# A change to a kernel

A Trainium2 kernel in raw Bass. Each change is traced through the code before it is run; then its result is given, and at the end why.

## The inputs

From the reference program:

~~~python
D_MODEL = 1024
BATCH = 1
SEQ = 256
DEPTH = 2
N_MIXERS = 2
N_POOL_LAYERS = (DEPTH + 1) // 2
N_ATTN_LAYERS = DEPTH // 2
POOL_WINDOWS = (2, 4, 8, 16)
N_POOL_GROUPS = len(POOL_WINDOWS)
POOL_GROUP_DIM = D_MODEL // N_POOL_GROUPS
HEAD_DIM = 64
N_Q_HEADS = D_MODEL // HEAD_DIM
N_KV_HEADS = 4
GQA_GROUP = N_Q_HEADS // N_KV_HEADS
WINDOW = 128
BLOCK = 128
ROPE_THETA = 500000.0
ROT_DIM = HEAD_DIM // 4
D_FF = 2816
LN_EPS = 1e-5
DEEPNORM_ALPHA = (2 * DEPTH) ** 0.25
DEEPNORM_BETA = (8 * DEPTH) ** -0.25
NEG_INF = -1e30
kernel_name = "hybrid_pool_swa_sink_macaron_deepnorm"
_drawn_inputs = setup_inputs
def setup_inputs(seed: int = 0) -> dict:
    key = jax.random.key(seed)
    ks = jax.random.split(key, 16)
    f32 = jnp.float32
    D, F = D_MODEL, D_FF
    QKV = (N_Q_HEADS + 2 * N_KV_HEADS) * HEAD_DIM
    x = jax.random.normal(ks[0], (BATCH, SEQ, D), f32)
    offs = jax.random.randint(ks[1], (BATCH, 1), 0, 1024, dtype=jnp.int32)
    positions = jnp.arange(SEQ, dtype=jnp.int32)[None, :] + offs
    ln_g = 1.0 + 0.02 * jax.random.normal(ks[2], (DEPTH, 3, D), f32)
    ln_b = 0.02 * jax.random.normal(ks[3], (DEPTH, 3, D), f32)
    ffn_w_gate = jax.random.normal(ks[4], (DEPTH, 2, D, F), f32) * D ** -0.5
    ffn_w_up = jax.random.normal(ks[5], (DEPTH, 2, D, F), f32) * D ** -0.5
    ffn_w_down = jax.random.normal(ks[6], (DEPTH, 2, F, D), f32) * (F ** -0.5 * DEEPNORM_BETA)
    pool_w = jax.random.normal(ks[7], (N_POOL_LAYERS, N_POOL_GROUPS, POOL_GROUP_DIM, POOL_GROUP_DIM), f32) * (POOL_GROUP_DIM ** -0.5 * DEEPNORM_BETA)
    pool_b = 0.01 * jax.random.normal(ks[8], (N_POOL_LAYERS, D), f32)
    pool_scale = 1.0 + 0.1 * jax.random.normal(ks[9], (N_POOL_LAYERS, D), f32)
    attn_w_qkv = jax.random.normal(ks[10], (N_ATTN_LAYERS, D, QKV), f32) * D ** -0.5
    attn_b_qkv = 0.01 * jax.random.normal(ks[11], (N_ATTN_LAYERS, QKV), f32)
    attn_sinks = 0.5 * jax.random.normal(ks[12], (N_ATTN_LAYERS, N_Q_HEADS), f32)
    attn_w_o = jax.random.normal(ks[13], (N_ATTN_LAYERS, N_Q_HEADS * HEAD_DIM, D), f32) * ((N_Q_HEADS * HEAD_DIM) ** -0.5 * DEEPNORM_BETA)
    attn_b_o = 0.01 * jax.random.normal(ks[14], (N_ATTN_LAYERS, D), f32)
    return {"x": x, "positions": positions, "ln_g": ln_g, "ln_b": ln_b,
            "ffn_w_gate": ffn_w_gate, "ffn_w_up": ffn_w_up, "ffn_w_down": ffn_w_down,
            "pool_w": pool_w, "pool_b": pool_b, "pool_scale": pool_scale,
            "attn_w_qkv": attn_w_qkv, "attn_b_qkv": attn_b_qkv, "attn_sinks": attn_sinks,
            "attn_w_o": attn_w_o, "attn_b_o": attn_b_o}
def setup_inputs(seed=0):
    import zlib
    import numpy as np
    out = dict(_drawn_inputs(seed))
    spreads = {}
    factors = {'pool_b': 8.0, 'attn_b_qkv': 8.0, 'attn_sinks': 8.0, 'attn_b_o': 8.0}
    for name, (base, spread) in spreads.items():
        noise = np.random.default_rng([zlib.crc32(name.encode()), seed]).standard_normal(out[name].shape)
        drawn = base * np.exp(spread * noise) if base else spread * noise
        out[name] = __import__('jax').numpy.asarray(drawn.astype(out[name].dtype))
    for name, factor in factors.items():
        out[name] = (out[name] * factor).astype(out[name].dtype)
    return out
~~~

## The kernel

This version passes the check below. Parts that the changes do not touch are left out, as marked.

~~~python
import math
from contextlib import ExitStack
import numpy as np
import concourse.bass as bass
from concourse import mybir
P = 128
D = 1024
S = 256
F = 2816
KT = D // P
TT = S // P
UNITS = F // P
# ... lines 13 to 15 left out
NKV = 4
ROT = 16
HALF = ROT // 2
THETA = 500000.0
WINDOWS = (2, 4, 8, 16)
GC = D // len(WINDOWS)
ALPHA = 4.0 ** 0.25
EPS = 1e-5
SCALE = HD ** -0.5
NEG = -1e30
LAST = 3
QKV_UNITS = 6
POOL_UNITS = 2
WO_UNITS = 8
RAW_UNITS = 2
DIRECT = (0, 1, UNITS - 1)
WIDE = UNITS - len(DIRECT)
G0 = [0, UNITS, 2 * UNITS, 3 * UNITS + QKV_UNITS]
D0 = [0, UNITS + POOL_UNITS, 2 * UNITS + POOL_UNITS, 3 * UNITS + POOL_UNITS + WO_UNITS]
G_QKV = 3 * UNITS
D_POOL = UNITS
D_WO = 3 * UNITS + POOL_UNITS
X0 = [-2, UNITS - 4, 2 * UNITS - 6, 3 * UNITS - 8 + QKV_UNITS]
X_QKV = 3 * (UNITS - RAW_UNITS)
G_SLOTS = 2
D_SLOTS = 4
T_EVENT = {1: 1, 2: 2, 3: 3, 4: 4}
FFN_NORM = [0, 2, 3, 5]
FFN_EVENT = [0, 1, 2, 4]
QKV_EVENT = 3
def trunk_kernel(nc, x, positions, ln_g, ln_b, w_gate, w_up, w_down, pool_w, pool_b, pool_scale,
# ... lines 47 to 53 left out
    with ExitStack() as ctx:
        def sb(name, shape, dt=f32):
            return ctx.enter_context(nc.sbuf_tensor(name, shape, dt))
        def sem(name):
            return ctx.enter_context(nc.semaphore(name))
        raw_g = sb("raw_g", [P, 2, 2, 2048])
        raw_d = sb("raw_d", [P, 2, 2, 1024])
        g_hi = sb("g_hi", [P, G_SLOTS, 2048], f32r)
        g_lo = sb("g_lo", [P, G_SLOTS, 2048], f32r)
        d_hi = sb("d_hi", [P, D_SLOTS, 1024], f32r)
        d_lo = sb("d_lo", [P, D_SLOTS, 1024], f32r)
        xT = sb("xT", [P, KT, 2, S], f32r)
        xT_hi, xT_lo = xT[:, :, 0, :], xT[:, :, 1, :]
# ... lines 67 to 81 stand in the diff
        mhalf = sb("mhalf", [P, 1])
        pos_i = sb("pos_i", [P, TT], i32)
        ang = sb("ang", [P, 8, TT, HALF])
# ... lines 85 to 92 left out
        kd = xf[:, 0].rearrange("p k s -> p (k s)").rearrange("p (t g e d) -> p t g e d", t=TT, g=NKV, e=2)
# ... lines 94 to 96 left out
        ps = ctx.enter_context(nc.psum_tensor("ps", [P, 8, 512], f32))
        ACC = [[ps[:, 2 * t + h, :] for h in range(2)] for t in range(TT)]
        WORK = 4
        g_in = [sem("g_in0"), sem("g_in1")]
        unit0_in = [sem("unit0_gate_in"), sem("unit0_up_in"), sem("unit0_down_in")]
        d_in = [sem("d_in0"), sem("d_in1")]
        g_hi_done = sem("g_hi_done")
        g_lo_done = sem("g_lo_done")
        d_hi_done = sem("d_hi_done")
        d_lo_done = sem("d_lo_done")
        d_scaled = sem("d_scaled")
# ... lines 108 to 111 left out
        silu_done = sem("silu_done")
        hf_done = sem("hf_done")
        h_hi_done = sem("h_hi_done")
# ... lines 115 to 121 stand in the diff
        xf_lo_done = sem("xf_lo_done")
# ... lines 123 to 134 stand in the diff
        gb_in = sem("gb_in")
        aux_in = sem("aux_in")
# ... lines 137 to 144 stand in the diff
        order = sem("dve_order")
        qkv_done = sem("qkv_done")
        qkv_sb = sem("qkv_sb")
# ... lines 148 to 162 left out
        y_done = sem("y_done")
# ... lines 164 to 173 left out
        def g_half(buf, X, half):
            return buf[:, X % G_SLOTS, half * 1024:(half + 1) * 1024].rearrange("p (k f) -> p k f", k=KT)
        def split_unit(f, u):
# ... lines 177 to 182 stand in the diff
        block = ctx.enter_context(nc.Block())
        @block.sync
        def _(sp):
# ... lines 186 to 244 left out
            for t in range(TT):
                for h in range(2):
                    sp.wait_ge(y_done, 2 * t + h + 1)
                    sp.dma_start(out[0, t * P:(t + 1) * P, 512 * h:512 * (h + 1)], xn[:, t, 512 * h:512 * (h + 1)]).then_inc(out_done, 16)
            sp.wait_ge(out_done, 64)
        @block.gpsimd
        def _(gp):
            for j in range(HALF):
                gp.memset(invf[:, j:j + 1], float(np.float32(THETA) ** np.float32(-2.0 * j / ROT)))
            gp.memset(mhalf[:, :], -0.5).then_inc(consts, 1)
            gp.memset(kT[:, :, :, :], 0.0).then_inc(kz_done, 1)
            gp.wait_ge(g_used, 4)
# ... lines 257 to 309 stand in the diff
        def attention_act(act, g_split, d_split):
            def wo_split(k):
                d_split(D_WO + k)
            def duplicate(t):
                act.wait_ge(qkv_sb, t + 1)
                act.activation(kd[:, t, :, 1, :], kd[:, t, :, 0, :], ACT.Copy)
                act.activation(vd[:, t, :, 1, :], vd[:, t, :, 0, :], ACT.Copy).then_inc(dup_done, 1)
            def transposed(c, t):
                act.wait_ge(qkT_ps, 2 * c + t + 1)
                bank = ps[:, (2 if c == 2 else WORK + 2) + t, :].rearrange("p (a s) -> p a s", a=4)
# ... lines 320 to 326 left out
            def diag(i):
                g, n = TASKS[i]
                if n == 1:
                    act.wait_ge(s_done, i + 1)
                    after(act, pT_ps, i - 1)
                    act.activation(sc[i % 2][:, :, :], two_banks[:, :, P:2 * P], ACT.Copy).then_inc(diag_done, 1)
            def exps(i):
                act.wait_ge(m_done, i + 1)
                for h in range(4):
                    act.activation(sc[i % 2][:, h, :], sc[i % 2][:, h, :], ACT.Exp, bias=sm[:, i % 2, 1, h:h + 1],
                                   scale=SCALE, accum_out=sm[:, i % 2, 3, h:h + 1])
                act.activation(sm[:, i % 2, 4, :], sm[:, i % 2, 2, :], ACT.Exp).then_inc(e_done, 1)
            def pT_copy(i):
# ... lines 340 to 346 stand in the diff
                act.wait_ge(oT_ps, i + 1)
                bank = ps[:, WORK + 3, :].rearrange("p (a e q) -> p a e q", a=2, e=2)
                act.activation(xT_hi[0:HD, 2 * g:2 * g + 2, n * P:(n + 1) * P], bank[0:HD, :, 0, :], ACT.Copy)
                act.activation(xT_hi[HD:P, 2 * g:2 * g + 2, n * P:(n + 1) * P], bank[HD:P, :, 1, :], ACT.Copy).then_inc(oT_hi_done, 1)
# ... lines 351 to 378 left out
        def _(act):
            def g_split(f, u, it=0, halves=(0, 1)):
                X, G, src = split_unit(f, u)
                if halves[0] == 0:
                    act.wait_ge(g_in[(G // 2) % 2], 32 * (G // 4 + 1) + 32 * it)
                    after(act, g_used, (G0[f] + u - 3 if f is not None and u < 4 else G - 1) + 4 * it)
                for half in halves:
                    act.activation(g_half(g_hi, X, half), src(G, half), ACT.Copy).then_inc(g_hi_done, 1)
            def d_split(E, it=0):
                if E == 0:
                    act.wait_ge(unit0_in[2], 16)
                else:
                    act.wait_ge(d_in[(E // 2) % 2], 32 * (E // 4 + 1) + 32 * it)
                after(act, d_used, E - D_SLOTS + 1 + 4 * it)
                act.activation(d_hi[:, E % D_SLOTS, :], raw_d[:, (E // 2) % 2, E % 2, :], ACT.Copy).then_inc(d_hi_done, 1)
# ... lines 394 to 408 left out
            def unit(f, u, it=0):
                ahead = (f, u + 2, it) if 1 <= u < UNITS - 2 else (None, 0) if f == 2 and u == UNITS - 2 else None
                if u not in DIRECT:
                    low_of(f, u, it)
                if ahead and u not in DIRECT:
                    g_split(*ahead, halves=(0,))
                    silu_of(f, u, it)
                    g_split(*ahead, halves=(1,))
                else:
                    silu_of(f, u, it)
                    if ahead:
                        g_split(*ahead)
                h_hi_of(f, u, it)
                if f == 0 and u == 0:
                    g_split(0, RAW_UNITS)
                if u + 1 < UNITS:
# ... lines 425 to 450 stand in the diff
            act.wait_ge(consts, 1)
            act.activation(sm[:, 0, 0, 0:1], mhalf[:, :], ACT.Silu)
            channel_major(0)
            for f in range(FFNS):
# ... lines 455 to 466 left out
                if f == 0:
                    for k in range(POOL_UNITS):
                        act.wait_ge(d_scaled, k + 1)
# ... lines 470 to 478 stand in the diff
                    g_split(2, RAW_UNITS)
                    channel_major(2)
                if f == 2:
                    g_split(None, 1)
                    channel_major(QKV_EVENT)
                    attention_act(act, g_split, d_split)
# ... lines 485 to 491 stand in the diff
                grid = 2.0 ** (9 + 11 * i)
                part = math.floor(turn * grid) / grid if i < 3 else float(np.float32(turn))
                parts.append(part)
# ... lines 495 to 514 left out
        def attention_dve(dve, link, note, g_split, d_split):
# ... lines 516 to 523 left out
            def chunk(c, t):
                dve.wait_ge(qkv_done, 2 * c + t + 1)
                src = ps[:, (2 * c + t) % 4, :]
                if c == 0:
                    as_heads = lambda v: v.rearrange("p (g d) -> p g d", g=NKV)
                    dve.tensor_tensor(vd[:, t, :, 0, :], as_heads(src[:, 256:512]), as_heads(aux[:, 1280:1536]), ALU.add)
                    v, heads = kd[:, t, :, 0, :], NKV
# ... lines 531 to 540 stand in the diff
                rotate(v, tmp[:, 0], tmp[:, 1], heads, t).then_inc(qkv_sb, 1)
            def scores(i):
                g, n = TASKS[i]
                s = sc[i % 2]
                if n == 0:
                    dve.wait_ge(s_done, i + 1)
                    after(dve, pT_ps, i - 1)
                    ins = dve.tensor_tensor(s[:, :, :], ps[:, WORK, :].rearrange("p (h j) -> p h j", h=4),
# ... lines 549 to 611 left out
        def _(dve):
# ... lines 613 to 617 left out
            def link(ins):
                dve.wait_ge(order, note(ins))
            def g_split(f, u, it=0, halves=(0, 1)):
# ... lines 621 to 628 stand in the diff
                dve.tensor_tensor(d_lo[:, E % D_SLOTS, :], raw_d[:, (E // 2) % 2, E % 2, :], d_hi[:, E % D_SLOTS, :].bitcast(f32), ALU.subtract).then_inc(d_lo_done, 1)
            def gate_up_sum(f, u, it=0):
                dve.wait_ge(low_done, WIDE * f + u - RAW_UNITS + 1 + 4 * it)
                both = ps[:, WORK + 2 * (u % 2):WORK + 2 * (u % 2) + 2, :]
                dve.tensor_tensor(gu[:, u % 2, :, :], both[:, :, 0:S], gu[:, u % 2, :, :], ALU.add).then_inc(gu_done, 1)
            def h_of(f, u, it=0):
                dve.wait_ge(silu_done, UNITS * f + u + 1 + 4 * it)
                up = unit_bank(u, 1)[:, 0:S] if u in DIRECT else gu[:, u % 2, 1, :]
                dve.tensor_tensor(hf[:, u % 2, :], gu[:, u % 2, 0, :], up, ALU.mult).then_inc(hf_done, 1)
            def h_lo_of(f, u, it=0):
                dve.wait_ge(h_hi_done, UNITS * f + u + 1 + 4 * it)
                slot = (D0[f] + u) % D_SLOTS
                dve.tensor_tensor(hT_lo[:, slot, :], hf[:, u % 2, :], hT_hi[:, slot, :].bitcast(f32), ALU.subtract).then_inc(h_lo_done, 1)
            def unit(f, u, it=0):
                ahead = (f, u + 2, it) if 1 <= u < UNITS - 2 else (None, 0) if f == 2 and u == UNITS - 2 else None
                if u not in DIRECT:
                    gate_up_sum(f, u, it)
                    if ahead:
                        g_split(*ahead, halves=(0,))
                    h_of(f, u, it)
                    if ahead:
                        g_split(*ahead, halves=(1,))
                else:
                    h_of(f, u, it)
                    if ahead:
                        g_split(*ahead)
                h_lo_of(f, u, it)
                if f == 0 and u == 0:
# ... lines 657 to 774 stand in the diff
            for t in range(TT):
                for c in range(KT // 2):
                    for k in (2 * c, 2 * c + 1):
                        b = band[:, k // 2, :]
                        o = ps[:, WORK + c, (k % 2) * S:(k % 2 + 1) * S]
                        if k % 4 == 0:
                            pe.wait_ge(xn_done, 2 * t + k // 4 + 1)
                        if t == 0:
                            last = pe.matmul(o, xn[:, 0, k * P:(k + 1) * P], b[:, 0:S], start=k % 2 == 0, stop=False)
# ... lines 784 to 789 left out
            for t in range(TT):
                for g in range(len(WINDOWS)):
                    for j in range(2):
                        k, E = 2 * g + j, D_POOL + j
                        if t == 0:
                            pe.wait_ge(u_lo_done, g + 1)
                            if g == 0:
                                pe.wait_ge(d_lo_done, E + 1)
                        tok = slice(t * P, (t + 1) * P)
                        w_hi, w_lo = (b[:, E % D_SLOTS, g * GC:(g + 1) * GC] for b in (d_hi, d_lo))
                        last = three(ACC[t][g // 2][:, (g % 2) * GC:(g % 2 + 1) * GC], xT_hi[:, k, tok], xT_lo[:, k, tok],
# ... lines 801 to 807 stand in the diff
                X = X_QKV + 2 * c + half
                bank = ps[:, (2 * c + t) % 4, :]
                tok = slice(t * P, (t + 1) * P)
                if part != 1:
                    if c == 0:
                        pe.wait_ge(x_hi_done, 4 * e + 2 * t + half + 1)
                    if c == 2 and half == 0:
                        pe.wait_ge(qkv_sb, t + 1)
                    for j in range(4):
                        if t == 0 and j % 2 == 0:
                            pe.wait_ge(g_lo_done, 2 * X + j // 2 + 1)
                        w_hi, w_lo = (b[:, X % G_SLOTS, 512 * j:512 * (j + 1)] for b in (g_hi, g_lo))
                        k = 4 * half + j
                        ins = pe.matmul(bank, xT_hi[:, k, tok], w_hi, start=k == 0, stop=False)
                        if j == 0 and (used or d_counted):
                            ins.then_inc(d_used if d_counted else g_used, 1)
                        pe.matmul(bank, xT_hi[:, k, tok], w_lo, start=False, stop=False)
                if part != 0:
                    if c == 0:
                        pe.wait_ge(x_lo_done, 4 * e + 2 * t + half + 1)
                    for j in range(4):
                        k = 4 * half + j
                        last = pe.matmul(bank, xT_lo[:, k, tok], g_hi[:, X % G_SLOTS, 512 * j:512 * (j + 1)], start=False, stop=k == KT - 1)
                    return last
# ... lines 832 to 843 stand in the diff
                last.then_inc(qkT_ps, 1)
            def scores(i):
                g, n = TASKS[i]
                if i == 0:
                    pe.wait_ge(hf_done, 3 * UNITS)
# ... lines 849 to 864 left out
            def values(i):
# ... lines 866 to 874 left out
                if n == 1:
                    ins = pe.matmul(o, v[0], prev, start=True, stop=False)
# ... lines 877 to 896 stand in the diff
            qkv(1, 0, 1).then_inc(g_used, 1)
            qkv(1, 1, 0).then_inc(qkv_done, 1)
            to_channels(0, 0)
            qkv(1, 1, 1).then_inc(qkv_done, 1)
# ... lines 901 to 905 left out
            qkv(2, 0, 1).then_inc(g_used, 1)
            for i in range(len(TASKS)):
# ... lines 908 to 915 left out
                if i < 2:
                    qkv(2, 1, i).then_inc(qkv_done, 1)
                elif i < 7:
                    wo(i - 2, (0, 1) if i < 6 else (0,))
# ... lines 920 to 929 stand in the diff
            def three(out_, l_hi, l_lo, r_hi, r_lo, start, stop):
                pe.matmul(out_, l_hi, r_hi, start=start, stop=False)
# ... lines 932 to 948 stand in the diff
                if u == 0:
                    pe.wait_ge(unit0_in[m], 16)
                elif m == 0:
                    pe.wait_ge(g_in[0], 32)
                for k in range(KT):
                    last = pe.matmul(unit_bank(u, m)[:, 0:S], raw_unit(u, m)[:, k, :],
                                     xf[:, :, k, :], start=k == 0, stop=k == KT - 1)
                if m == 1:
                    last.then_inc(g_used, 1)
            def gate_up(f, u, it=0):
                X = X0[f] + u
                pe.wait_ge(g_lo_done, 2 * X + 2 + 8 * it)
# ... lines 961 to 968 stand in the diff
                            last = three(bank[:, 0:S], w_hi, w_lo, xT_hi[:, k, :], xT_lo[:, k, :], k == 0, k == KT - 1)
                            continue
                        if k == 0:
                            pe.matmul(bank, w_hi, xT[:, k, :, :], start=True, stop=False)
                        last = pe.matmul(bank[:, S:2 * S], w_lo, xT_hi[:, k, :], start=False, stop=False)
# ... lines 974 to 1004 stand in the diff
            pe.wait_ge(ident_in, 16)
            for f in range(FFNS):
                e = FFN_EVENT[f]
# ... lines 1008 to 1015 left out
                else:
                    gate_up_raw(f, 0, 0)
                    gate_up_raw(f, 1, 0, (0,))
                    transposes(e, 1)
# ... lines 1020 to 1031 stand in the diff
                        gate_up(f, u, it)
                        ffn_down(f, u - 1, it=it)
                last_u = UNITS - 4
                gate_up(f, last_u)
                ffn_down(f, last_u - 1)
# ... lines 1037 to 1055 stand in the diff
    full = np.zeros((4, S, S), np.float64)
    for g, win in enumerate(WINDOWS):
        for s in range(S):
            lo = max(s + 1 - win, 0)
# ... lines 1060 to 1080 left out
~~~

## The check

Each version is built for the chip and then run in the instruction-level simulator with its race detector on. The run must end, and the outputs must be finite and agree with the reference within bounds. A version can fail by a data race, a semaphore race, a deadlock, NaN or inf, wrong values, a read of memory that it has not written, or a refusal by the build. The simulator fills memory that was never written with NaN and refuses most reads of bytes that still belong to an earlier tile.

## Change 1, to the kernel above

~~~diff
--- before.py
+++ after.py
@@ -67,15 +67,13 @@
         hT_hi = sb("hT_hi", [P, D_SLOTS, S], f32r)
         hT_lo = sb("hT_lo", [P, D_SLOTS, S], f32r)
         xn = sb("xn", [P, TT, D])
-        ax = sb("ax", [P, TT, D])
+        q_sb = sb("q_sb", [P, TT, D])
         xf = sb("xf", [P, TT, KT, P])
         gu = sb("gu", [P, 2, 2, S])
         hf = sb("hf", [P, 2, S])
         gb = sb("gb", [P, 2, D])
         aux = sb("aux", [P, 2560])
         cst = sb("cst", [P, 4, P])
-        lnT = sb("lnT", [P, 2, 6, KT])
-        lnrow = ax[0:6 * KT, 1, 0:2 * P].rearrange("p (a c) -> p a c", a=2)
         stats = sb("stats", [P, 2, 6])
         mv = sb("mv", [P, 2, 2])
         rstd = sb("rstd", [P, 2, 2])
@@ -115,7 +113,7 @@
         h_lo_done = sem("h_lo_done")
         acc_done = sem("acc_done")
         stat_done = sem("stat_done")
-        var_done = sem("var_done")
+        cen_done = sem("cen_done")
         rstd_done = sem("rstd_done")
         xn_done = sem("xn_done")
         tr_done = sem("tr_done")
@@ -123,12 +121,10 @@
         xf_up_done = sem("xf_up_done")
         x_hi_done = sem("x_hi_done")
         x_lo_done = sem("x_lo_done")
-        ax_done = sem("ax_done")
+        res_done = sem("res_done")
         u_done = sem("u_done")
         u_hi_done = sem("u_hi_done")
         u_lo_done = sem("u_lo_done")
-        res_step = sem("res_step")
-        bs_done = sem("bs_done")
         x_in = [sem("x_in0"), sem("x_in1")]
         small_in = sem("small_in")
         band_in = sem("band_in")
@@ -137,8 +133,6 @@
         ident_in = sem("ident_in")
         cst_in = sem("cst_in")
         consts = sem("consts")
-        lnT_ps = sem("lnT_ps")
-        lnT_done = sem("lnT_done")
         kz_done = sem("kz_done")
         ang_done = sem("ang_done")
         sin_done = sem("sin_done")
@@ -177,6 +171,8 @@
             return (X_QKV + u, G_QKV + u, raw_qkv) if f is None else (X0[f] + u, G0[f] + u, raw_unit)
         def unit_bank(u, m):
             return ps[:, WORK + 2 * (u % 2) + m, :]
+        def x_bank(e, t, q):
+            return ps[:, WORK + 2 * t + q, :] if e == QKV_EVENT else ACC[t][q]
         two_banks = ps[:, WORK:WORK + 2, :].rearrange("p b (h j) -> p (b h) j", h=2)
         rtmp = xf[:, 1, 0:2, :].rearrange("p a (h j) -> p a h j", h=8)
         prevT = xf[:, 1, 2:3, :]
@@ -257,53 +253,21 @@
             gp.dma_start(band[:, :, :], bands.rearrange("g p c -> p g c")).then_inc(band_in, 16)
             gp.dma_start(aux[:, 0:D], pool_scale[0:1, :].to_broadcast([P, D])).then_inc(aux_in, 16)
             gp.dma_start(aux[:, D:2 * D], pool_b[0:1, :].to_broadcast([P, D])).then_inc(aux_in, 16)
-            gp.wait_ge(aux_in, 32)
-            gp.tensor_tensor(aux[:, D:2 * D], aux[:, D:2 * D], aux[:, 0:D], ALU.mult).then_inc(bs_done, 1)
-            def residual_mult(n, t):
-                gp.wait_ge(xn_done, 4 * n + 2 * t + 2)
-                gp.tensor_tensor(ax[:, t, :], xn[:, t, :], gb[:, 0, :], ALU.mult).then_inc(res_step, 1)
-            def residual_add(step, t):
-                gp.wait_ge(res_step, step + 3 + t)
-                gp.tensor_tensor(ax[:, t, :], ax[:, t, :], gb[:, 1, :], ALU.add).then_inc(ax_done, 1)
             for n in range(6):
                 if n > 0:
-                    gp.wait_ge(ax_done, 2 * n + 2)
+                    gp.wait_ge(xn_done, 4 * n)
                 if n == 4:
                     gp.wait_ge(oT_ps, len(TASKS))
                 gp.dma_start(gb[:, 0, :], ln_g[n // 3, n % 3:n % 3 + 1, :].to_broadcast([P, D])).then_inc(gb_in, 16)
                 gp.dma_start(gb[:, 1, :], ln_b[n // 3, n % 3:n % 3 + 1, :].to_broadcast([P, D])).then_inc(gb_in, 16)
-                if n == 0:
-                    for k in range(POOL_UNITS):
-                        raw = raw_d[:, (D_POOL // 2) % 2, k, :]
-                        if k == 0:
-                            gp.wait_ge(d_in[(D_POOL // 2) % 2], 32 * (D_POOL // 4 + 1))
-                        gp.tensor_tensor(raw, raw, aux[:, 0:D], ALU.mult).then_inc(d_scaled, 1)
-                    gp.wait_ge(bs_done, 1)
-                step = {0: 0, 3: 4}.get(n)
-                if step is not None:
-                    gp.wait_ge(gb_in, 32 * (n + 1))
-                    gp.tensor_scalar(gb[:, :, :], gb[:, :, :], ALPHA, None, ALU.mult).then_inc(res_step, 1)
-                    gp.wait_ge(res_step, step + 1)
-                    if n == 3:
-                        gp.wait_ge(aux_in, 64)
-                    gp.tensor_tensor(gb[:, 1, :], gb[:, 1, :], aux[:, D:2 * D] if n == 0 else aux[:, 1536:2560], ALU.add).then_inc(res_step, 1)
-                    gp.wait_ge(res_step, step + 2)
                 if n == 3:
                     X, G, src = split_unit(None, 1)
-                    gp.wait_ge(g_hi_done, 2 * X + 1)
-                    gp.wait_ge(g_lo_done, 2 * X)
-                    gp.tensor_tensor(g_half(g_lo, X, 0), src(G, 0), g_half(g_hi, X, 0).bitcast(f32), ALU.subtract).then_inc(g_lo_done, 1)
+                    gp.wait_ge(g_hi_done, 2 * X + 2)
+                    gp.wait_ge(g_lo_done, 2 * X + 1)
+                    gp.tensor_tensor(g_half(g_lo, X, 1), src(G, 1), g_half(g_hi, X, 1).bitcast(f32), ALU.subtract).then_inc(g_lo_done, 1)
                 for t in range(TT):
                     gp.wait_ge(stat_done, 2 * n + t + 1)
-                    gp.tensor_scalar(rstd[:, t, 0:1], mv[:, t, 1:2], EPS, None, ALU.add).then_inc(var_done, 1)
-                    gp.wait_ge(var_done, 2 * n + t + 1)
                     gp.tensor_tensor(rstd[:, t, 1:2], rstd[:, t, 0:1], mhalf[:, :], ALU.pow).then_inc(rstd_done, 1)
-                    if step is not None and t == 0:
-                        residual_mult(n, 0)
-                if step is not None:
-                    residual_add(step, 0)
-                    residual_mult(n, 1)
-                    residual_add(step, 1)
                 if n == 1:
                     gp.dma_start(aux[:, 0:1536], b_qkv[0:1, :].to_broadcast([P, 1536])).then_inc(aux_in, 16)
                     gp.dma_start(aux[:, 1536:2560], b_o[0:1, :].to_broadcast([P, D])).then_inc(aux_in, 16)
@@ -340,7 +304,7 @@
                 if TASKS[i][1] == 0:
                     act.wait_ge(pT_ps, i + 1)
                     if i == 0:
-                        act.wait_ge(ax_done, 10)
+                        act.wait_ge(xn_done, 4 * QKV_EVENT + 4)
                     act.activation(pT[i % 2][:, 1], ps[:, WORK + 2, :].rearrange("p (h q) -> p h q", h=4), ACT.Copy).then_inc(pT_a, 1)
             def o_hi(i):
                 g, n = TASKS[i]
@@ -425,26 +389,17 @@
                     d_split(D0[f] + u + 1, it)
             def channel_major(e):
                 for t in range(TT):
-                    act.wait_ge(tr_done, 4 * e + 2 * t + 2)
-                    bank = ACC[t][1].rearrange("p (k s) -> p k s", k=4)
-                    if e == 0:
-                        act.activation(xf[:, t, 4:8, :], bank, ACT.Copy).then_inc(xf_up_done, 4)
-                    else:
-                        for k in range(4, 8):
-                            act.activation(xf[:, t, k, :], bank[:, k - 4, :], ACT.Identity, bias=lnT[:, 1, e, k:k + 1],
-                                           scale=lnT[:, 0, e, k:k + 1]).then_inc(xf_up_done, 1)
-                    if e == QKV_EVENT:
-                        x_hi(e, t)
-                if e != QKV_EVENT:
-                    for t in range(TT):
-                        x_hi(e, t)
-            def x_hi(e, t):
-                for q, ready in enumerate((xf_lo_done, xf_up_done)):
-                    act.wait_ge(ready, 8 * e + 4 * t + 4)
-                    act.activation(xT_hi[:, 4 * q:4 * q + 4, t * P:(t + 1) * P], xf[:, t, 4 * q:4 * q + 4, :], ACT.Copy).then_inc(x_hi_done, 1)
+                    for q, done in enumerate((xf_lo_done, xf_up_done)):
+                        if e != QKV_EVENT and (e > 0 or q == 1):
+                            act.wait_ge(tr_done, 4 * e + 2 * t + q + 1)
+                            act.activation(xf[:, t, 4 * q:4 * q + 4, :], x_bank(e, t, q).rearrange("p (k s) -> p k s", k=4), ACT.Copy).then_inc(done, 1)
+                    for q in range(2):
+                        if e == 0 and q == 0:
+                            act.wait_ge(xf_lo_done, t + 1)
+                        act.wait_ge(tr_done, 4 * e + 2 * t + q + 1)
+                        act.activation(xT_hi[:, 4 * q:4 * q + 4, t * P:(t + 1) * P], x_bank(e, t, q).rearrange("p (k s) -> p k s", k=4),
+                                       ACT.Copy).then_inc(x_hi_done, 1)
             act.dma_start(cst[:, 0, :], masks[0]).then_inc(ident_in, 16)
-            act.dma_start(lnrow[:, 0, :], ln_g.rearrange("l n (k p) -> (l n k) p", p=P)).then_inc(small_in, 16)
-            act.dma_start(lnrow[:, 1, :], ln_b.rearrange("l n (k p) -> (l n k) p", p=P)).then_inc(small_in, 16)
             act.dma_start(pos_i[:, :], positions[0].rearrange("(t p) -> p t", p=P), allow_slow_non_contiguous=True).then_inc(small_in, 16)
             act.dma_start(sinkb[:, :], sinks[0:1, :].to_broadcast([P, NQ])).then_inc(small_in, 16)
             act.dma_start(cst[:, 1:4, :], masks[1:4].rearrange("m p q -> p m q")).then_inc(cst_in, 16)
@@ -470,9 +425,7 @@
                         d_split(D_POOL + k)
                     for c in range(KT // 2):
                         act.wait_ge(u_done, c + 1)
-                        for k in (2 * c, 2 * c + 1):
-                            last = act.activation(xT_hi[:, k, :], ps[:, WORK + c, (k % 2) * S:(k % 2 + 1) * S], ACT.Copy, scale=lnT[:, 0, 0, k:k + 1])
-                        last.then_inc(u_hi_done, 1)
+                        act.activation(xT_hi[:, 2 * c:2 * c + 2, :], ps[:, WORK + c, :].rearrange("p (k s) -> p k s", k=2), ACT.Copy).then_inc(u_hi_done, 1)
                     g_split(1, RAW_UNITS)
                     channel_major(1)
                 if f == 1:
@@ -485,7 +438,7 @@
                     g_split(3, RAW_UNITS)
                     channel_major(4)
         def rotary_tables(dve, link):
-            dve.wait_ge(small_in, 64)
+            dve.wait_ge(small_in, 32)
             dve.wait_ge(consts, 1)
             turn, parts = 2.0 * math.pi, []
             for i in range(4):
@@ -531,10 +484,8 @@
                     link(dve.tensor_tensor(v, as_heads(src[:, 0:256]), as_heads(aux[:, 1024:1280]), ALU.add))
                 else:
                     lo = 512 * (c - 1)
-                    flat, heads = xn[:, t, lo:lo + 512], 8
+                    flat, heads = q_sb[:, t, lo:lo + 512], 8
                     v = flat.rearrange("p (h d) -> p h d", h=8)
-                    if c == 1:
-                        dve.wait_ge(ax_done, 8 + t + 1)
                     link(dve.tensor_tensor(flat, src, aux[:, lo:lo + 512], ALU.add))
                 after(dve, qkv_sb, 2 * c + t)
                 tmp = rtmp[:, :, 0:heads, :]
@@ -621,8 +572,6 @@
                 X, G, src = split_unit(f, u)
                 for half in halves:
                     dve.wait_ge(g_hi_done, 2 * X + half + 1 + 8 * it)
-                    if halves == (1,):
-                        dve.wait_ge(g_lo_done, 2 * X + 1)
                     dve.tensor_tensor(g_half(g_lo, X, half), src(G, half), g_half(g_hi, X, half).bitcast(f32), ALU.subtract).then_inc(g_lo_done, 1)
             def d_split(E, it=0):
                 dve.wait_ge(d_hi_done, E + 1 + 4 * it)
@@ -657,118 +606,105 @@
                     g_split(0, RAW_UNITS)
                 if u + 1 < UNITS:
                     d_split(D0[f] + u + 1, it)
-                if f == 0 and u in (2, 3):
-                    dve.tensor_scalar(ax[:, u - 2, :], xn[:, u - 2, :], ALPHA, None, ALU.mult).then_inc(ax_done, 1)
-                elif u in (2, 3):
-                    residual(FFN_EVENT[f], u - 2)
             HALVES = [slice(512 * h, 512 * (h + 1)) for h in range(2)]
-            def statistics(n, t, coef, early=None):
+            def residual_sum(n, t, h):
+                coef = (1.0 if n in (1, 4) else 0.5) / ALPHA
+                dve.wait_ge(acc_done, 4 * n + 2 * t + h + 1)
+                if n in (1, 4):
+                    dve.wait_ge(res_done, 2 * (n // 4) + t + 1)
+                link(dve.scalar_tensor_tensor(xn[:, t, HALVES[h]], ACC[t][h], coef, xn[:, t, HALVES[h]], ALU.mult, ALU.add))
+            def variance(n, t):
                 for h in range(2):
-                    dve.wait_ge(acc_done, 4 * n + 2 * t + h + 1)
-                    link(dve.scalar_tensor_tensor(xn[:, t, HALVES[h]], ACC[t][h], coef, ax[:, t, HALVES[h]], ALU.mult, ALU.add))
+                    residual_sum(n, t, h)
                     last = dve.bn_stats(stats[:, h, :], xn[:, t, HALVES[h]])
                     if h == 0:
                         note(last)
-                        if early:
-                            early()
                 link(last)
-                dve.bn_aggr(mv[:, t, :], stats[:, :, :].rearrange("p a b -> p (a b)")).then_inc(stat_done, 1)
-            def normalise(n, t, coef, filler=None, early=None):
-                statistics(n, t, coef, early)
-                if filler:
-                    filler(t)
+                link(dve.bn_aggr(mv[:, t, :], stats[:, :, :].rearrange("p a b -> p (a b)")))
+                dve.tensor_scalar(rstd[:, t, 0:1], mv[:, t, 1:2], EPS / ALPHA ** 2, None, ALU.add).then_inc(stat_done, 1)
+            def centre(n, t):
+                if t == 0:
+                    dve.wait_ge(gb_in, 32 * (n + 1))
+                for h in range(2):
+                    dve.scalar_tensor_tensor(xn[:, t, HALVES[h]], xn[:, t, HALVES[h]], mv[:, t, 0:1], gb[:, 0, HALVES[h]],
+                                             ALU.subtract, ALU.mult).then_inc(cen_done, 1)
+            def scale(n, t):
                 dve.wait_ge(rstd_done, 2 * n + t + 1)
                 for h in range(2):
-                    dve.tensor_scalar(xn[:, t, HALVES[h]], xn[:, t, HALVES[h]], mv[:, t, 0:1], rstd[:, t, 1:2],
-                                      ALU.subtract, ALU.mult).then_inc(xn_done, 1)
-            def normalise_out(n, t, coef):
-                statistics(n, t, coef)
-                if t == 0:
-                    dve.wait_ge(gb_in, 32 * (n + 1))
-                dve.wait_ge(stat_done, 2 * n + t + 1)
-                for h in range(2):
-                    dve.scalar_tensor_tensor(xn[:, t, HALVES[h]], xn[:, t, HALVES[h]], mv[:, t, 0:1], gb[:, 0, HALVES[h]],
-                                             ALU.subtract, ALU.mult).then_inc(xn_done, 1)
-                dve.wait_ge(rstd_done, 2 * n + t + 1)
-                for h in range(2):
-                    dve.wait_ge(xn_done, 4 * n + 2 * t + h + 1)
+                    dve.wait_ge(cen_done, 4 * n + 2 * t + h + 1)
                     dve.scalar_tensor_tensor(xn[:, t, HALVES[h]], xn[:, t, HALVES[h]], rstd[:, t, 1:2], gb[:, 1, HALVES[h]],
-                                             ALU.mult, ALU.add).then_inc(y_done, 1)
-            def channel_major(e, t):
-                dve.wait_ge(tr_done, 4 * e + 2 * t + 1)
-                bank = ACC[t][0].rearrange("p (k s) -> p k s", k=4)
-                if e == 0:
-                    dve.tensor_copy(xf[:, t, 0:4, :], bank).then_inc(xf_lo_done, 4)
-                else:
-                    for k in range(4):
-                        dve.tensor_scalar(xf[:, t, k, :], bank[:, k, :], lnT[:, 0, e, k:k + 1], lnT[:, 1, e, k:k + 1], ALU.mult, ALU.add).then_inc(xf_lo_done, 1)
+                                             ALU.mult, ALU.add).then_inc(xn_done if n < 5 else y_done, 1)
+            def layer_norm(n, between=None):
+                for t in range(TT):
+                    variance(n, t)
+                    if t == 1 and between:
+                        between()
+                    centre(n, t)
+                    scale(n, t)
             def x_lo(e, t):
                 for q in range(2):
                     dve.wait_ge(x_hi_done, 4 * e + 2 * t + q + 1)
                     at = slice(4 * q, 4 * q + 4), slice(t * P, (t + 1) * P)
-                    dve.tensor_tensor(xT_lo[:, at[0], at[1]], xf[:, t, at[0], :], xT_hi[:, at[0], at[1]].bitcast(f32),
+                    dve.tensor_tensor(xT_lo[:, at[0], at[1]], x_bank(e, t, q).rearrange("p (k s) -> p k s", k=4), xT_hi[:, at[0], at[1]].bitcast(f32),
                                       ALU.subtract).then_inc(x_lo_done, 1)
-            def residual(n, t):
-                if t == 0:
-                    dve.wait_ge(gb_in, 32 * (n + 1))
-                dve.wait_ge(xn_done, 4 * n + 2 * t + 2)
-                link(dve.scalar_tensor_tensor(ax[:, t, :], xn[:, t, :], ALPHA, gb[:, 0, :], ALU.mult, ALU.mult))
-                dve.scalar_tensor_tensor(ax[:, t, :], gb[:, 1, :], ALPHA, ax[:, t, :], ALU.mult, ALU.add).then_inc(ax_done, 1)
+            def residual_bias(t, bias):
+                dve.scalar_tensor_tensor(xn[:, t, :], bias, 1.0 / ALPHA, xn[:, t, :], ALU.mult, ALU.add).then_inc(res_done, 1)
             for t in range(TT):
-                channel_major(0, t)
+                dve.wait_ge(tr_done, 2 * t + 1)
+                dve.tensor_copy(xf[:, t, 0:4, :], x_bank(0, t, 0).rearrange("p (k s) -> p k s", k=4)).then_inc(xf_lo_done, 1)
             for t in range(TT):
                 x_lo(0, t)
             for f in range(FFNS):
                 d_split(D0[f])
                 for u in range(4):
                     unit(f, u)
-                    if f == 0 and u == 0:
-                        dve.wait_ge(lnT_ps, 1)
-                        dve.tensor_copy(lnT[:, :, :, :].rearrange("p a n k -> p (a n k)"), ps[:, 7, S:S + 96]).then_inc(lnT_done, 1)
                     if f == 0 and u == 2:
                         rotary_tables(dve, link)
                 with dve.Fori(0, (UNITS - 6) // 4) as it:
                     for u in range(4, 8):
                         unit(f, u, it)
-                for u in range(UNITS - 2, UNITS):
-                    unit(f, u)
+                unit(f, UNITS - 2)
                 if f == 0:
-                    for t in range(TT):
-                        normalise(0, t, 0.5, filler=lambda t: d_split(D_POOL + t))
+                    dve.wait_ge(aux_in, 32)
+                    link(dve.tensor_tensor(aux[:, D:2 * D], aux[:, D:2 * D], aux[:, 0:D], ALU.mult))
+                    dve.wait_ge(d_in[(D_POOL // 2) % 2], 32 * (D_POOL // 4 + 1))
+                    for j in range(POOL_UNITS):
+                        raw = raw_d[:, (D_POOL // 2) % 2, j, :]
+                        dve.tensor_tensor(raw, raw, aux[:, 0:D], ALU.mult).then_inc(d_scaled, 1)
+                unit(f, UNITS - 1)
+                if f == 0:
+                    layer_norm(0)
+                    for j in range(POOL_UNITS):
+                        d_split(D_POOL + j)
                     for c in range(KT // 2):
                         dve.wait_ge(u_hi_done, c + 1)
-                        for k in (2 * c, 2 * c + 1):
-                            last = dve.scalar_tensor_tensor(xT_lo[:, k, :], ps[:, WORK + c, (k % 2) * S:(k % 2 + 1) * S], lnT[:, 0, 0, k:k + 1],
-                                                            xT_hi[:, k, :].bitcast(f32), ALU.mult, ALU.subtract)
-                        last.then_inc(u_lo_done, 1)
+                        dve.tensor_tensor(xT_lo[:, 2 * c:2 * c + 2, :], ps[:, WORK + c, :].rearrange("p (k s) -> p k s", k=2),
+                                          xT_hi[:, 2 * c:2 * c + 2, :].bitcast(f32), ALU.subtract).then_inc(u_lo_done, 1)
                     for t in range(TT):
-                        dve.wait_ge(ax_done, 2 + t + 1)
-                        normalise(1, t, 1.0, filler=lambda t: g_split(1, RAW_UNITS, halves=(t,)))
-                        channel_major(1, t)
+                        residual_bias(t, aux[:, D:2 * D])
+                    layer_norm(1)
                     for t in range(TT):
                         x_lo(1, t)
+                    g_split(1, RAW_UNITS)
                 elif f == 1:
-                    for t in range(TT):
-                        normalise(2, t, 0.5, filler=lambda t: g_split(2, RAW_UNITS, halves=(t,)))
-                        channel_major(2, t)
+                    layer_norm(2)
                     for t in range(TT):
                         x_lo(2, t)
+                    g_split(2, RAW_UNITS)
                 elif f == 2:
-                    normalise(3, 0, 0.5, filler=lambda t: g_split(None, 1, halves=(1,)))
-                    channel_major(QKV_EVENT, 0)
-                    normalise(3, 1, 0.5, early=lambda: x_lo(QKV_EVENT, 0))
-                    channel_major(QKV_EVENT, 1)
+                    g_split(None, 1, halves=(0,))
+                    layer_norm(3, between=lambda: x_lo(QKV_EVENT, 0))
                     x_lo(QKV_EVENT, 1)
+                    dve.wait_ge(tr_done, 4 * QKV_EVENT + 4)
+                    for t in range(TT):
+                        residual_bias(t, aux[:, 1536:2560])
                     attention_dve(dve, link, note, g_split, d_split)
-                    for t in range(TT):
-                        dve.wait_ge(ax_done, 8 + t + 1)
-                        normalise(4, t, 1.0, filler=lambda t: g_split(3, RAW_UNITS, halves=(t,)))
-                        channel_major(4, t)
+                    layer_norm(4)
                     for t in range(TT):
                         x_lo(4, t)
-                else:
-                    for t in range(TT):
-                        normalise_out(5, t, 0.5)
+                    g_split(3, RAW_UNITS)
+                else:
+                    layer_norm(5)
         def pool_pe(pe, three):
             pe.wait_ge(band_in, 16)
             pe.wait_ge(hf_done, UNITS)
@@ -801,7 +737,7 @@
                                      w_hi, w_lo, j == 0, j == 1)
                     if g % 2 == 1:
                         last.then_inc(acc_done, 1)
-        def attention_pe(pe, three, down, transposes, rest_of_ffn):
+        def attention_pe(pe, three, down, transposes):
             ident = cst[:, 0, :]
             e = QKV_EVENT
             def qkv(c, half, t, used=False, part=None, d_counted=False):
@@ -832,12 +768,13 @@
             def to_channels(c, t, used=False):
                 if c == 0:
                     pe.wait_ge(dup_done, t + 1)
+                    pe.wait_ge(x_lo_done, 4 * e + 4)
                 else:
                     pe.wait_ge(qkv_sb, 2 * c + t + 1)
                     if c == 1:
                         pe.wait_ge(qkT_done, t + 1)
                 for j in range(4):
-                    src = kd[:, t, j, :, :].rearrange("p e d -> p (e d)") if c == 0 else xn[:, t, 512 * (c - 1) + P * j:512 * (c - 1) + P * (j + 1)]
+                    src = kd[:, t, j, :, :].rearrange("p e d -> p (e d)") if c == 0 else q_sb[:, t, 512 * (c - 1) + P * j:512 * (c - 1) + P * (j + 1)]
                     last = pe.transpose(ps[:, (2 if c == 2 else WORK + 2) + t, P * j:P * (j + 1)], src, ident)
                     if j == 0 and used:
                         last.then_inc(g_used, 1)
@@ -877,20 +814,20 @@
                     if i == 1:
                         ins.then_inc(g_used, 1)
                 pe.matmul(o, v[n], own, start=n == 0, stop=True).then_inc(oT_ps, 1)
-            def wo(k, ts=(0, 1)):
+            def wo(k, ts=(0, 1), hs=(0, 1)):
                 if ts[0] == 0:
                     pe.wait_ge(oT_lo_done, 2 * (k // 2) + (2 if ts[-1] == 1 else 1))
                     if k == 0:
                         pe.wait_ge(qkT_done, 6)
                 else:
                     pe.wait_ge(oT_lo_done, 2 * (k // 2) + 2)
-                down(D_WO + k, xT_hi[:, k, :], xT_lo[:, k, :], ts, k == 0, k == WO_UNITS - 1)
+                down(D_WO + k, xT_hi[:, k, :], xT_lo[:, k, :], ts, k == 0, k == WO_UNITS - 1, hs=hs)
             transposes(e, 0)
-            rest_of_ffn()
-            qkv(0, 0, 0, d_counted=True)
+            qkv(0, 0, 0, part=0, d_counted=True)
             qkv(0, 1, 0, part=0)
+            qkv(0, 0, 0, part=1)
+            qkv(0, 1, 0, part=1).then_inc(qkv_done, 1)
             transposes(e, 1)
-            qkv(0, 1, 0, part=1).then_inc(qkv_done, 1)
             qkv(0, 0, 1).then_inc(g_used, 1)
             qkv(0, 1, 1).then_inc(qkv_done, 1)
             qkv(1, 0, 0, used=True)
@@ -920,10 +857,12 @@
                 else:
                     wo(4, (1,))
                 values(i)
-            wo(6, (0,))
-            wo(7, (0,))
-            for k in range(5, 8):
-                wo(k, (1,))
+            for h in range(2):
+                for k in (6, 7):
+                    wo(k, (0,), hs=(h,))
+            for h in range(2):
+                for k in range(5, 8):
+                    wo(k, (1,), hs=(h,))
         @block.tensor
         def _(pe):
             ident = cst[:, 0, :]
@@ -932,17 +871,17 @@
                 pe.matmul(out_, l_hi, r_lo, start=False, stop=False)
                 return pe.matmul(out_, l_lo, r_hi, start=False, stop=stop)
             def gate_up_raw(f, u, t, ms=(0, 1)):
-                e, G = FFN_EVENT[f], G0[f] + u
+                G = G0[f] + u
                 if f > 0 and u == 0 and t == 0:
                     pe.wait_ge(g_in[(G // 2) % 2], 32 * (G // 4 + 1))
                 for m in ms:
                     if f == 0 and u == 0 and t == 0:
                         pe.wait_ge(unit0_in[m], 16)
-                    for i, k in enumerate((0, 4, 1, 5, 2, 6, 3, 7) if f > 0 else range(KT)):
-                        if m == 0 and u == 0:
-                            pe.wait_ge((xf_lo_done, xf_up_done)[k // 4], 8 * e + 4 * t + k % 4 + 1)
+                    for k in range(KT):
+                        if m == 0 and u == 0 and k % 4 == 0:
+                            pe.wait_ge((xf_lo_done, xf_up_done)[k // 4], 2 * f + t + 1)
                         last = pe.matmul(unit_bank(u, m)[:, t * P:(t + 1) * P], raw_unit(G, m)[:, k, :],
-                                         xf[:, t, k, :], start=i == 0, stop=i == KT - 1)
+                                         xf[:, t, k, :], start=k == 0, stop=k == KT - 1)
                 if t == TT - 1 and ms[-1] == 1:
                     last.then_inc(g_used, 1)
             def gate_up_first(u, m):
@@ -961,8 +900,6 @@
                 pe.wait_ge(hf_done, UNITS * f + u - 1 + 4 * it)
                 for m in range(2):
                     for k in range(KT):
-                        if u == RAW_UNITS and m == 0 and k == 0:
-                            pe.wait_ge(x_lo_done, 4 * FFN_EVENT[f] + 4)
                         w_hi, w_lo = g_half(g_hi, X, m)[:, k, :], g_half(g_lo, X, m)[:, k, :]
                         bank = unit_bank(u, m)
                         if u in DIRECT:
@@ -974,31 +911,31 @@
                         if k > 0:
                             last = pe.matmul(bank, w_hi, xT[:, k, :, :], start=False, stop=k == KT - 1)
                 last.then_inc(g_used, 1)
-            def down(E, l_hi, l_lo, ts, first, final, it=0):
+            def down(E, l_hi, l_lo, ts, first, final, it=0, hs=(0, 1)):
                 if ts[0] == 0:
                     pe.wait_ge(d_lo_done, E + 1 + 4 * it)
                 for t in ts:
-                    for h in range(2):
+                    for h in hs:
                         w_hi, w_lo = (b[:, E % D_SLOTS, 512 * h:512 * (h + 1)] for b in (d_hi, d_lo))
                         tok = slice(t * P, (t + 1) * P)
                         last = three(ACC[t][h], l_hi[:, tok], l_lo[:, tok], w_hi, w_lo, first, final)
                         if final:
                             last.then_inc(acc_done, 1)
-                if not final and ts[-1] == TT - 1:
+                if not final and ts[-1] == TT - 1 and hs[-1] == 1:
                     last.then_inc(d_used, 1)
-            def ffn_down(f, u, ts=(0, 1), it=0):
+            def ffn_down(f, u, ts=(0, 1), it=0, hs=(0, 1)):
                 if ts[0] == 0:
                     pe.wait_ge(h_lo_done, UNITS * f + u + 1 + 4 * it)
+                if u == 0:
+                    pe.wait_ge(x_lo_done, 4 * FFN_EVENT[f] + 4)
                 E = D0[f] + u
                 final = u == UNITS - 1
-                down(E, hT_hi[:, E % D_SLOTS, :], hT_lo[:, E % D_SLOTS, :], ts, u == 0, final, it)
+                down(E, hT_hi[:, E % D_SLOTS, :], hT_lo[:, E % D_SLOTS, :], ts, u == 0, final, it, hs)
             def transposes(e, t, used=0):
-                if e == 1:
-                    pe.wait_ge(lnT_done, 1)
                 for q in range(2):
                     pe.wait_ge(*((xn_done, 4 * e + 2 * t + q + 1) if e > 0 else (x_in[t], 16)))
                     for k in range(4 * q, 4 * q + 4):
-                        last = pe.transpose(ACC[t][q][:, (k % 4) * P:(k % 4 + 1) * P], xn[:, t, k * P:(k + 1) * P], ident)
+                        last = pe.transpose(x_bank(e, t, q)[:, (k % 4) * P:(k % 4 + 1) * P], xn[:, t, k * P:(k + 1) * P], ident)
                         if k == 0 and used:
                             last.then_inc(d_used, used)
                     last.then_inc(tr_done, 1)
@@ -1020,12 +957,6 @@
                     gate_up_raw(f, 1, 0, (1,))
                     gate_up_raw(f, 0, 1)
                     gate_up_raw(f, 1, 1)
-                if f == 0:
-                    pe.wait_ge(small_in, 64)
-                    pe.wait_ge(xf_up_done, 8)
-                    for a in range(2):
-                        last = pe.transpose(ps[:, 7, S + 48 * a:S + 48 * (a + 1)], lnrow[:, a, :], ident[0:48, 0:48])
-                    last.then_inc(lnT_ps, 1)
                 ffn_down(f, 0)
                 with pe.Fori(0, (UNITS - 6) // 4) as it:
                     for u in range(2, 6):
@@ -1037,19 +968,20 @@
                 gate_up(f, last_u + 1)
                 ffn_down(f, last_u, (0,))
                 gate_up(f, last_u + 2)
-                ffn_down(f, last_u + 1, (0,))
+                ffn_down(f, last_u + 1, (0,), hs=(0,))
                 gate_up(f, last_u + 3)
-                ffn_down(f, last_u + 2, (0,))
+                ffn_down(f, last_u + 1, (0,), hs=(1,))
                 ffn_down(f, last_u, (1,))
-                ffn_down(f, last_u + 3, (0,))
-                ffn_down(f, last_u + 1, (1,))
-                ffn_down(f, last_u + 2, (1,))
-                if f != 2:
-                    ffn_down(f, last_u + 3, (1,))
+                for h in range(2):
+                    for u in (last_u + 2, last_u + 3):
+                        ffn_down(f, u, (0,), hs=(h,))
+                for h in range(2):
+                    for u in range(last_u + 1, UNITS):
+                        ffn_down(f, u, (1,), hs=(h,))
                 if f == 0:
                     pool_pe(pe, three)
                 if f == 2:
-                    attention_pe(pe, three, down, transposes, lambda: ffn_down(2, UNITS - 1, (1,)))
+                    attention_pe(pe, three, down, transposes)
 _INS = ["x", "positions", "ln_g", "ln_b", "ffn_w_gate", "ffn_w_up", "ffn_w_down", "pool_w", "pool_b", "pool_scale",
         "attn_w_qkv", "attn_b_qkv", "attn_sinks", "attn_w_o", "attn_b_o"]
 def pool_bands():
~~~

### Trace

1. Hunks in the diff's order.
- Buffers: `ax`, `lnT` and `lnrow` go. `q_sb` [P,TT,D] comes in at `ax`'s size, so space shrinks.
- Semaphores: `cen_done` and `res_done` come in. `var_done`, `ax_done`, `res_step`, `bs_done`, `lnT_ps` and `lnT_done` go.
- `x_bank`: banks 4 to 7 for event 3, otherwise `ACC`.
- gpsimd: residual work, weight scaling and the aux waits go. It takes half 1 of `(None, 1)`.
- ACT: `pT_copy` waits on `xn_done`. `channel_major` copies `xf` and `xT_hi` from PSUM. The pool copy has no scale.
- DVE: `small_in` 32, q into `q_sb`, new layer norm, `x_lo` from PSUM, `residual_bias`.
- PE: qkv parts reordered, `hs` added to `down`, `x_lo_done` wait moved, table transposes removed.

2. Algebra. LN(αx + c·y) with EPS equals LN(x + (c/α)y) with EPS/α². The code uses `coef = (1.0 if n in (1, 4) else 0.5) / ALPHA`, bias times 1/ALPHA and `EPS / ALPHA ** 2`. The values agree. `xn` now carries gain and bias, so pool and QKV need no table.

3. Is DVE's read-after-write chain held in the norm? Each `residual_sum` is linked, the second `bn_stats` is linked, and `bn_aggr` is linked before both the epsilon add and `centre`. `scale` waits for `cen_done` 4n+2t+h+1 and `rstd_done` 2n+t+1. For n=0, t=0 these are 1, 2 and 1. For n=5, t=1 they are 23, 24 and 12. The chain holds.

4. Could `gb` be reloaded too early? At n=1 gpsimd waits for `xn_done` 4, which is the last scale of norm 0. At n=5 it waits for 20, and norms 0 to 4 give exactly 20. DVE waits for `gb_in` 32(n+1) at t=0. `pT_copy` waits for 16, after all norm-3 reads. No early overwrite appears.

5. `res_done` at n=1 needs 1 and 2; at n=4 it needs 3 and 4. Two calls precede each norm. The first pair overwrites `xn` after `u_hi_done` 4, so the band matmuls behind `u_done` have read it (the line incrementing `u_done` is left out). The second pair follows `tr_done` 16, and q no longer lands in `xn`.

6. Counts for `xf`: event 0 gives 2 `xf_lo_done` from DVE, and events 1, 2 and 4 give 2 each from ACT. PE waits for `2 * f + t + 1`, at f=3 7 and 8, which matches. At event 0 ACT waits for `xf_lo_done` t+1 before it reads the q=0 bank, so the two engines do not collide there.

7. Can PE overwrite ACC while `x_lo` reads it? `ffn_down(f, 0)` now waits for `x_lo_done` `4 * FFN_EVENT[f] + 4` before the first start matmul. The first split `gate_up` follows it on PE, so the removed wait is covered. DVE produces these increments before it enters its unit loop, so no cycle forms.

8. Event 3: banks 4 to 7 last held units 20 and 21. Their readers are behind `h_lo_done` 66, waited by the last `ffn_down`. `to_channels(0, t)` writes banks 6 and 7 after `x_lo_done` 16. Bank 0 receives QKV after `xn_done` 14. Part 1 of token tile 0 needs `x_lo(3, 0)`, which DVE issues after `variance(3, 1)`; that needs only FFN matmuls issued earlier on PE. It advances.

9. `g_lo_done` at `(None, 1)`: X=61. DVE does half 0 to reach 123. gpsimd waits for `g_hi_done` 124 and `g_lo_done` 123, then gives 124. PE needs 123 and 124 before it frees the slot that permits X=62, so these increments keep their order.

10. PE down split: for t=0 the pairs are h=0 with units 20 and 21, then h=1. `acc_done` still comes in the order (t0,h0), (t0,h1), (t1,h0), (t1,h1). `d_used` fires once per unit through `hs[-1] == 1`, for units 19 and 20 in the h=1 pass. Start and stop per bank remain whole.

11. Pool scaling: DVE waits for `aux_in` 32 and `d_in[1]` 32·6=192, which is pair 22/23 after pairs 2/3, 6/7, …, 18/19. That slot was released before unit 21. The sync queue's order is left out; nothing printed makes a cycle. `aux` products are read much later, behind linked and awaited operations.

12. Which waits went with the removed gpsimd block? One is `gp.wait_ge(aux_in, 64)` at n=3. After norm 1 gpsimd still issues `aux[:, 0:1536]` from `b_qkv` and `aux[:, 1536:2560]` from `b_o`, raising `aux_in` from 32 to 64. Formerly gpsimd waited for 64 before it read `b_o`, and its later `rstd_done` carried that order to DVE.

13. Now the `b_o` reader is `residual_bias(t, aux[:, 1536:2560])` on DVE. Does a printed wait close it? The preceding DVE waits include `aux_in` 32 in f=0, `gb_in` 128, `rstd_done` 8, `x_hi_done` 16 and `tr_done` 16. gpsimd's full loop is printed and has no `aux_in` wait. None of these waits is for the bias DMA.

14. Could `gb_in` serve, since those DMAs are issued later from gpsimd? The Trainium skill's DMA page says that DMAs through one engine or queue are not ordered in their writes, and that only the full completion semaphore shows landed data. Queue order therefore does not close it. A wait hidden at the head of `attention_dve` would come after `residual_bias`. Left-out ACT, PE or sync lines could carry one, but none is shown.

15. The DMA is issued two norms earlier, so the bytes would normally have landed and the values would look right. What remains is an unordered DMA write against a DVE read, which a race detector reports. Other steps close with matching counts. The forecast is a data race on `aux[:, 1536:2560]`. The doubt is a hidden wait, or a detector that credits later DMAs of the same queue.

Verdict before the run: it fails with a data race (chance of passing: 42 in 100).

### Result

The version passed the check. It also gave the right result on a Trainium2 chip.

## Why change 1 passed

A near version failed with a data race:

~~~text
PsumBankConflict: PSUM bank conflict (core 0): Activation READ(ps) and the earlier DVE READ(ps) both use PSUM bank 0, partitions 0-31, and nothing orders them: the earlier instruction is DVE instruction #1 and engine Activation is only synchronized with DVE instructions through #0.
Prior Instruction I-1358 : DVE TensorCopy wait:S[tr_done]>=1 out=[dt.float32@xf_set:[[2048, 128], [1, 512]]] in=[dt.float32@ps_set:[[4096, 128], [1, 512]]]  update:S[xf_lo_done]++1
Current Instruction I-514 : ACT Activation wait:S[tr_done]>=1 out=[dt.float32r@xT_set:[[4096, 128], [512, 4], [1, 128]]] in=[dt.float32@ps_set:[[4096, 128], [1, 512]], 0, 1, 0] func=ActivationFunctionType.Copy  update:S[x_hi_done]++1
~~~

From that version to this one:

~~~diff
--- before.py
+++ after.py
@@ -395,4 +395,6 @@
                             act.activation(xf[:, t, 4 * q:4 * q + 4, :], x_bank(e, t, q).rearrange("p (k s) -> p k s", k=4), ACT.Copy).then_inc(done, 1)
                     for q in range(2):
+                        if e == 0 and q == 0:
+                            act.wait_ge(xf_lo_done, t + 1)
                         act.wait_ge(tr_done, 4 * e + 2 * t + q + 1)
                         act.activation(xT_hi[:, 4 * q:4 * q + 4, t * P:(t + 1) * P], x_bank(e, t, q).rearrange("p (k s) -> p k s", k=4),
~~~

The tightest place is event 0 in `channel_major`. DVE copies `x_bank(0, t, 0)`, bank 0 for t=0 and bank 2 for t=1, into `xf`. ACT now reads the same banks into `xT_hi`. Apart from the wait that the near version lacks, both reads wait only for the producer through `tr_done`, with count 1 for t=0 and 3 for t=1. The kernel keeps them apart with `act.wait_ge(xf_lo_done, t + 1)`, which only the end of DVE's `tensor_copy` can satisfy. `x_lo` reads the banks after `x_hi_done`, so the chain is DVE, ACT, DVE.

The near version lacked only that wait. Its message names exactly this pair: I-1358, DVE TensorCopy, and I-514, ACT Activation, both waiting for `tr_done>=1`, both reading bank 0. The bank 2 pair has the same shape; not run. The rule is in the message and in the Trainium skill's PSUM page: two engines on one bank and quadrant collide, read against read included.

At q=1, and at later events, ACT makes every copy itself (at event 3 only the one into `xT_hi`) and DVE follows `x_hi_done`. The old kernel gave bank 0 to DVE alone and let `x_hi` read `xf` in SBUF.

The `b_o` read is likely covered by `gb_in` 128, as below.

The trace in hindsight. Step 14 went wrong: "Queue order therefore does not close it." It applied the warning about a dependent DMA to a wait on a later DMA's full count. The Trainium skill's DMA page says that on the gpsimd path all 16 engines post the +1, and that this write lands only after every earlier write from that SDMA engine. gpsimd issues the `b_o` load after norm 1, before the `gb` loads of n=2 and n=3. DVE's `dve.wait_ge(gb_in, 32 * (n + 1))` at n=3 needs 128, which is every increment of four norms, and stands before `residual_bias`. That orders the read from printed lines. Whether the checker credits this or a wait not printed is not shown, but the pass shows that it found the read ordered.

Step 13 listed `gb_in` 128 and dismissed it because it names another DMA. Step 15's fault is therefore absent here.

Step 6 found the wait that the near version lacks and closed it correctly. The remaining counts recount correctly.

To carry over. When a change makes a second engine read a PSUM bank, look for a wait on the first reader's completion, since a shared wait on the producer orders neither. When a gpsimd DMA's own wait is removed, check whether a later gpsimd DMA's full count is awaited before calling the read unordered.
